# A change to a kernel

A Trainium2 kernel in raw Bass. Each change is traced through the code before it is run; then its result is given, and at the end why.

## The inputs

From the reference program:

~~~python
D_MODEL = 1024
BATCH = 1
SEQ = 128
DEPTH = 2
DEC_BATCH = 1
DEC_SEQ = 256
PAST_LEN = 128
GRID_W = 64
HA = 4
DHA = 64
A_W = HA * 2 * DHA
POOL_WINDOWS = (2, 4, 8, 16)
POOL_G = 4
POOL_GC = 128
POOL_W = POOL_G * POOL_GC
HC = 8
KVC = 2
REPC = HC // KVC
DHC = 64
WINDOW = 128
C_W = HC * DHC
N_BRANCH = 3
BRANCH_W = 512
QBLK = 128
SPLITS = (A_W, A_W, A_W, POOL_W, C_W, KVC * DHC, KVC * DHC)
IN_W = sum(SPLITS)
ROPE_BASE = 10000.0
ROT_HALF = 32
D_FF = 2816
N_EXP = 8
TOP_K = 2
D_FF_E = 1408
N_DENSE = (DEPTH + 1) // 2
N_MOE = DEPTH // 2
EPS = 1e-6
NEG_INF = -1e30
kernel_name = "hybrid_diffusion_prefix_step"
F32 = jnp.float32
_drawn_inputs = setup_inputs
def setup_inputs(seed: int = 0) -> dict:
    key = jax.random.key(seed)
    ks = iter(jax.random.split(key, 40))
    def nrm(shape, scale=1.0):
        return jax.random.normal(next(ks), shape, F32) * scale
    def gain(shape):
        return 1.0 + nrm(shape, 0.05)
    D = D_MODEL
    return {
        "x_prompt": nrm((BATCH, SEQ, D)),
        "x_sample": nrm((DEC_BATCH, DEC_SEQ, D)),
        "cache_diff_k": nrm((DEC_BATCH, DEPTH, PAST_LEN, HA, 2, DHA)),
        "cache_diff_v": nrm((DEC_BATCH, DEPTH, PAST_LEN, HA, 2 * DHA)),
        "cache_win_k": nrm((DEC_BATCH, DEPTH, PAST_LEN, KVC, DHC)),
        "cache_win_v": nrm((DEC_BATCH, DEPTH, PAST_LEN, KVC, DHC)),
        "c": nrm((DEC_BATCH, D)),
        "c_ctx": nrm((D,)),
        "w_ada": nrm((DEPTH, D, 6 * D), 0.5 * D ** -0.5),
        "b_ada": nrm((DEPTH, 6 * D), 0.01),
        "norm1_g": gain((DEPTH, D)),
        "norm2_g": gain((DEPTH, D)),
        "w_in": nrm((DEPTH, D, IN_W), D ** -0.5),
        "w_gate": nrm((DEPTH, D, N_BRANCH * D), D ** -0.5),
        "lam_p": nrm((DEPTH, 4, DHA), 0.1),
        "subln_g": gain((DEPTH, 2 * DHA)),
        "w_pool": nrm((DEPTH, POOL_G, POOL_GC, POOL_GC), POOL_GC ** -0.5),
        "pool_scale": gain((DEPTH, POOL_W)),
        "sink": nrm((DEPTH, HC), 0.5),
        "w_branch": nrm((DEPTH, N_BRANCH, BRANCH_W, D), BRANCH_W ** -0.5),
        "w_out": nrm((DEPTH, D, D), D ** -0.5),
        "w_ff_gate": nrm((N_DENSE, D, D_FF), D ** -0.5),
        "w_ff_up": nrm((N_DENSE, D, D_FF), D ** -0.5),
        "w_ff_down": nrm((N_DENSE, D_FF, D), D_FF ** -0.5),
        "w_router": nrm((N_MOE, D, N_EXP), D ** -0.5),
        "w_ex_gate": nrm((N_MOE, N_EXP, D, D_FF_E), D ** -0.5),
        "w_ex_up": nrm((N_MOE, N_EXP, D, D_FF_E), D ** -0.5),
        "w_ex_down": nrm((N_MOE, N_EXP, D_FF_E, D), D_FF_E ** -0.5),
        "final_g": gain((D,)),
    }
def setup_inputs(seed=0):
    import zlib
    import numpy as np
    out = dict(_drawn_inputs(seed))
    spreads = {}
    factors = {'cache_win_k': 3.122,
     'cache_win_v': 3.073,
     'b_ada': 2.898,
     'subln_g': 4.454,
     'pool_scale': 4.079,
     'sink': 22.681,
     'norm2_g': 2.674}
    for name, (base, spread) in spreads.items():
        noise = np.random.default_rng([zlib.crc32(name.encode()), seed]).standard_normal(out[name].shape)
        drawn = base * np.exp(spread * noise) if base else spread * noise
        out[name] = __import__('jax').numpy.asarray(drawn.astype(out[name].dtype))
    for name, factor in factors.items():
        out[name] = (out[name] * factor).astype(out[name].dtype)
    return out
~~~

## The kernel

This version passes the check below. Parts that the changes do not touch are left out, as marked.

~~~python
import math
from contextlib import ExitStack
import numpy as np
import concourse.bass as bass
from concourse import mybir
F32 = mybir.dt.float32
F32R = mybir.dt.float32r
ALU = mybir.AluOpType
ACT = mybir.ActivationFunctionType
X = mybir.AxisListType.X
P = 128
D = 1024
KD = D // P
DEPTH = 2
BLK = 3
T = BLK * P
# ... lines 17 to 23 left out
IN_W = 3 * A_COLS + 512 + HC * DHC + 2 * KVC * DHC
D_FF = 2816
F_U = 1408
# ... lines 27 to 32 stand in the diff
ORDER = (1, 0, 2)
N_MIX = N_WIN + 3 * 6 + 4
GU = KF
DOWN = ((0, 1), (2, 3), (4, 5), (6, 7), (8,), (9,), (10,))
UNIT = GU + len(DOWN)
assert N_MIX % RING == 0 and UNIT % RING == 0
BASE = (0, N_MIX + N_HALF * UNIT)
# ... lines 40 to 43 left out
N_ADA = 6 * D // P
ADA_RING = 2
R_BADA, R_N1, R_N2, R_PS, R_SUB, R_C, R_CTX, R_FIN, R_END = 0, 48, 56, 64, 68, 69, 77, 85, 93
SH1, SC1, G1, SH2, SC2, G2 = (8 * i for i in range(6))
def shape_constants():
    ident = np.eye(P, dtype=np.float32)
# ... lines 50 to 69 left out
    rope = np.zeros((P, 2, 2, 32), np.float32)
    for b in range(2):
        a = ang[b * P:(b + 1) * P].reshape(P, 32)
# ... lines 73 to 82 stand in the diff
    with ctx:
        top = [(nc.sbuf_base + 31) // 32 * 32]
        sb_end = nc.sbuf_base + nc.sbuf_bytes_remaining
        def at(name, cols, offset, dt=F32, shape=None):
            return nc.alloc_sbuf_tensor_at(name, [P] + list(shape or [cols]), dt, offset=offset)
        def place(name, shape, dt=F32):
            n = int(np.prod(shape)) * 4
            t = nc.alloc_sbuf_tensor_at(name, [P] + list(shape), dt, offset=top[0])
            top[0] += (n + 31) // 32 * 32
            return t
        def sem(name):
            return ctx.enter_context(nc.semaphore(name))
# ... lines 95 to 100 stand in the diff
        hlo = place("hlo", [KD, T], F32R)
        scratch_at = top[0]
        macc = place("macc", [KD, T])
        gbuf_at = top[0]
# ... lines 105 to 111 stand in the diff
        ones = place("ones", [P])
        epsc = place("epsc", [1])
        wpool = place("wpool", [4, P])
# ... lines 115 to 117 left out
        mods = place("mods", [DEPTH, N_ADA, 2])
# ... lines 119 to 121 left out
        nsink = place("nsink", [DEPTH, HC])
        lamp = place("lamp", [DEPTH, 2])
        neglam = place("neglam", [DEPTH])
# ... lines 125 to 130 stand in the diff
        qTA = place("qTA", [4, T])
        kTA = place("kTA", [4, 512])
        qTC = place("qTC", [4, T])
# ... lines 134 to 146 left out
        xtok = at("xtok", BLK * D, scratch_at, shape=[BLK, D])
        poolm = at("poolm", POOL_COLS, scratch_at, shape=[4, T + 2 * P])
        hidhi = at("hidhi", KF * T, shared, F32R, [KF, T])
# ... lines 150 to 156 stand in the diff
        assert top[0] <= sb_end, (top[0], sb_end)
        assert shared + 2 * KF * T * 4 + 6144 <= sb_end
        ident = cst[:, 0:P]
# ... lines 160 to 162 left out
        ps = ctx.enter_context(nc.psum_tensor("ps", [P, 8, 512], F32))
        def pair(g):
            return ps[:, 2 * g:2 * g + 2, 0:T]
        raw_in = [sem(f"raw_in{j}") for j in range(RING)]
        hi_done, lo_done, mm_done = sem("hi_done"), sem("lo_done"), sem("mm_done")
# ... lines 168 to 172 left out
        sq_done, ssq_done, xn_done, hf_done = sem("sq_done"), sem("ssq_done"), sem("xn_done"), sem("hf_done")
# ... lines 174 to 176 left out
        poolm_in, kv_out = sem("poolm_in"), sem("kv_out")
        pool_mm, pool_ev, pooly_mm = sem("pool_mm"), sem("pool_ev"), sem("pooly_mm")
        s_done, nmax_done, e_done, p_done = sem("s_done"), sem("nmax_done"), sem("e_done"), sem("p_done")
        tp_done, pt_evac, pv_done, o_evac = sem("tp_done"), sem("pt_evac"), sem("pv_done"), sem("o_evac")
        osq_done, oss_done, on_done = sem("osq_done"), sem("oss_done"), sem("on_done")
# ... lines 182 to 188 stand in the diff
        rms_done, orms_done = sem("rms_done"), sem("orms_done")
        lam_done, lam_sums, chain_p = sem("lam_done"), sem("lam_sums"), sem("chain_p")
        rt_sub, rt_exp, wrout_in = sem("rt_sub"), sem("rt_exp"), sem("wrout_in")
# ... lines 192 to 210 left out
        def _(sp):
            def halves(n, dst, src, axis_cols=None):
                if n >= RING:
                    sp.wait_ge(lo_done, n - RING + 1)
                for i in range(2):
                    sp.dma_start(dst[i], src[i]).then_inc(raw_in[n % RING], 16)
            def k_by_cols(n, w, k, c0, width):
                d = raw[:, n % RING, 0:k * width].rearrange("p (k c) -> p k c", k=k)
                s = w.rearrange("(k p) c -> p k c", p=P)[:, :, c0:c0 + width]
# ... lines 220 to 225 stand in the diff
                    n = l * N_ADA + j
                    if n >= ADA_RING:
                        sp.wait_ge(ada_used, n - ADA_RING + 1)
                    sp.dma_start(ada[:, n % ADA_RING], w[:, :, j * P:(j + 1) * P]).then_inc(ada_in[n % ADA_RING], 16)
            sp.dma_start(cst[:, :], const[:, 0:C_POOL]).then_inc(init_in, 16)
# ... lines 231 to 245 left out
            for l in range(DEPTH):
                for s in range(N_WIN):
                    k_by_cols(BASE[l] + s, a["w_in"][l], KD, 256 * s, 256)
                for o, br in enumerate(ORDER):
                    for half in range(2):
                        for j in range(2):
                            k_by_cols(gate_slot(l, o, half, j), a["w_gate"][l], KD,
                                      br * D + 512 * half + 256 * j, 256)
# ... lines 254 to 287 stand in the diff
            pool.memset(ones[:, :], 1.0).then_inc(ones_set, 1)
            def layer_loads(l):
                if l == 0:
                    pool.wait_ge(v_ev, 2)
                    pool.wait_ge(lam_done, DEPTH)
# ... lines 293 to 304 left out
                pool.dma_start(poolm[:, :, :].rearrange("p g c -> p (g c)"), const[:, C_POOL:C_POOL + POOL_COLS]).then_inc(poolm_in, 16)
            layer_loads(0)
# ... lines 307 to 312 stand in the diff
                pe.matmul(out, s[0], m[0], start=first, stop=False, **kw)
                pe.matmul(out, s[0], m[1], start=False, stop=False, **kw)
                return pe.matmul(out, s[1], m[0], start=False, stop=last, **kw)
# ... lines 316 to 470 left out
            def out_projection(l):
                pe.wait_ge(merged_ready, l + 1)
                pe.wait_ge(gate_evac, 12 * (l + 1))
                for j in range(4):
                    n = out_slot(l, j)
                    pe.wait_ge(lo_done, n + 1)
                    if j >= 2:
# ... lines 478 to 502 stand in the diff
                    for s in range(GU):
                        pe.wait_ge(lo_done, u * UNIT + (n0 + s + 1))
                        if s == 1:
                            pe.wait_ge(unit_done, u + u0)
# ... lines 507 to 543 left out
            for l in range(DEPTH):
# ... lines 545 to 549 left out
                branch(l, 1)
                attention(l, 1)
# ... lines 552 to 560 stand in the diff
                for k in range(KD):
                    mm = pe.transpose(ps[:, 2 * b + k // 4, (k % 4) * P:(k % 4 + 1) * P],
# ... lines 563 to 565 left out
        def _(act):
            copy = ACT.Copy
# ... lines 568 to 576 left out
            def modulate(i):
# ... lines 578 to 580 left out
                for k in range(KD):
                    for v, t in ((0, slice(P, T)), (1, slice(0, P))):
                        act.activation(macc[:, k, t], macc[:, k, t], ACT.Identity,
# ... lines 584 to 589 stand in the diff
                g = s % 2
                src = ps[:, 2 * g:2 * g + 2, :].rearrange("p a c -> p (a c)")[:, 0:BLK * 256].rearrange(
# ... lines 592 to 700 left out
            def units(l):
                n0 = BASE[l] + N_MIX
                h0 = 0 if l == 0 else N_HALF * GU
                with act.Fori(0, N_HALF if l == 0 else N_EXP) as u:
                    def unit_hi(s):
                        act.wait_ge(raw_in[s % RING], u * (32 * UNIT // RING) + 32 * ((n0 + s) // RING + 1))
                        act.wait_ge(mm_done, u * UNIT + (n0 + s - RING + 1))
                        used = len(DOWN[s - GU]) * D if GU <= s < UNIT else SLOT
                        act.activation(whi[:, s % RING, 0:used], raw[:, s % RING, 0:used], copy).then_inc(hi_done, 1)
                    for s in range(UNIT):
                        unit_hi(s + 2)
                        if s < GU:
                            act.wait_ge(mm_done, u * UNIT + (n0 + s + 1))
# ... lines 714 to 719 stand in the diff
            act.activation(cols[:, :, :], ps[:, 4, 0:256].rearrange("p (l c) -> p l c", l=2)[:, :, 0:R_END],
                           copy).then_inc(v_ev, 1)
            act.wait_ge(v_ev, 1)
            act.activation(silc[:, :, :], cols[:, 0, R_C:R_FIN].rearrange("p (v k) -> p v k", v=2),
                           ACT.Silu).then_inc(silc_ready, 1)
# ... lines 725 to 729 left out
            for l in range(DEPTH):
# ... lines 731 to 755 left out
                act.wait_ge(merge_done, 6 * (l + 1))
                act.activation(hhi[:, :, :], macc[:, :, :], copy).then_inc(mh_done, 1)
                for j in range(4):
                    hi(out_slot(l, j + 2))
# ... lines 760 to 772 stand in the diff
                act.activation(macc[:, k, :], macc[:, k, :], copy, scale=cols[:, 0, R_FIN + k:R_FIN + k + 1]
                               ).then_inc(chain_m, 1)
            for b in range(BLK):
# ... lines 776 to 779 left out
                dst = y_prompt[0] if b == 0 else y_sample[0, (b - 1) * P:b * P]
# ... lines 781 to 784 left out
        def _(dve):
            count = [0]
            def link(ins):
                count[0] += 1
                ins.then_inc(chain_v, 1)
                dve.wait_ge(chain_v, count[0])
            def lo(n):
                dve.wait_ge(hi_done, n + 1)
                dve.tensor_tensor(wlo[:, n % RING, :], raw[:, n % RING, :], whi[:, n % RING, :].bitcast(F32),
                                  ALU.subtract).then_inc(lo_done, 1)
            def normalise(i):
                dve.wait_ge(rms_done, i + 1)
# ... lines 797 to 803 stand in the diff
            def modulations(l):
                dve.wait_ge(ada_read, 1 + l * N_ADA // 2)
# ... lines 806 to 892 left out
            def residual(l, n, j):
                dve.wait_ge(mm_done, n + 1)
                for c in range(2):
                    m = 2 * j + c
                    for v, t in ((0, slice(P, T)), (1, slice(0, P))):
                        x = dve.scalar_tensor_tensor(xT[:, m, t], ps[:, 2 * (n % 2) + c, t], mods[:, l, G1 + m, v:v + 1],
# ... lines 899 to 927 stand in the diff
                per = 2 + (l == 1)
                c0 = 0 if l == 0 else N_HALF * GU * 2
                with dve.Fori(0, N_HALF if l == 0 else N_EXP) as u:
                    def unit_lo(s):
                        used = len(DOWN[s - GU]) * D if GU <= s < UNIT else SLOT
                        dve.wait_ge(hi_done, u * UNIT + (n0 + s + 1))
                        dve.tensor_tensor(wlo[:, s % RING, 0:used], raw[:, s % RING, 0:used],
                                          whi[:, s % RING, 0:used].bitcast(F32), ALU.subtract).then_inc(lo_done, 1)
                    def hop(ins, s, i):
                        ins.then_inc(chain_u, 1)
                        dve.wait_ge(chain_u, u * (GU * per) + (c0 + s * per + i))
                    for s in range(UNIT):
                        unit_lo(s + 2)
                        if s < GU:
                            dve.wait_ge(sil_done, u * GU + (h0 + s + 1))
                            hop(dve.tensor_tensor(val[:, s % 2, :], sil[:, s % 2, :], ps[:, 2 * (s % 2) + 1, 0:T], ALU.mult), s, 1)
                            if l == 1:
                                hop(dve.tensor_tensor(val[:, s % 2, :], val[:, s % 2, :], gbc[:, bass.ds(u, 1), :].rearrange("p a t -> p (a t)"), ALU.mult), s, 2)
                            hop(dve.tensor_copy(hidhi[:, s, :], val[:, s % 2, :]), s, per)
                            dve.tensor_tensor(hidlo[:, s, :], val[:, s % 2, :], hidhi[:, s, :].bitcast(F32),
                                              ALU.subtract).then_inc(hid_done, 1)
                    dve.wait_ge(mm_done, u * UNIT + (n0 + UNIT))
                    for m in range(KD):
                        for v, t, src in ((0, slice(P, T), ps[:, 2 + m // 2, (m % 2) * 256:(m % 2 + 1) * 256]),
                                          (1, slice(0, P), ps[:, 6 + m // 4, (m % 4) * P:(m % 4 + 1) * P])):
                            x = dve.scalar_tensor_tensor(xT[:, m, t], src, mods[:, l, G2 + m, v:v + 1], xT[:, m, t],
                                                         ALU.mult, ALU.add)
                    x.then_inc(unit_done, 1)
# ... lines 956 to 967 left out
            for l in range(DEPTH):
# ... lines 969 to 988 left out
                dve.tensor_tensor(hlo[:, :, :], macc[:, :, :], hhi[:, :, :].bitcast(F32), ALU.subtract).then_inc(merged_ready, 1)
                for j in range(4):
                    lo(out_slot(l, j + 2))
                    residual(l, out_slot(l, j), j)
# ... lines 993 to 1001 stand in the diff
        "sink", "w_branch", "w_out", "w_ff_gate", "w_ff_up", "w_ff_down", "w_router", "w_ex_gate", "w_ex_up",
        "w_ex_down", "final_g"]
# ... lines 1004 to 1014 left out
    const = shape_constants()
# ... lines 1016 to 1021 left out
~~~

## The check

Each version is built for the chip and then run in the instruction-level simulator with its race detector on. The run must end, and the outputs must be finite and agree with the reference within bounds. A version can fail by a data race, a semaphore race, a deadlock, NaN or inf, wrong values, a read of memory that it has not written, or a refusal by the build. The simulator fills memory that was never written with NaN and refuses most reads of bytes that still belong to an earlier tile. The race detector takes semaphore waits and drains, with what follows from them, as order. Queue order serves between TensorE's matmuls and transposes, except in the row-tile case below; on another engine it does not order a compute instruction's write after an earlier compute instruction's read, whatever the distance. It also counts as data races, when nothing orders them, two engines on one PSUM bank and 32-partition quadrant, reads included; two matmuls from different row tiles of one tiling mode into one bank and quadrant; and two Pool instructions in which different Q7 cores both read or both write the same 16 partitions, the cores being counted from each operand's start partition. A wait on an engine's compute instruction covers its earlier compute instructions. Most reads of SBUF or PSUM bytes last written under another tensor's name are refused, padding included.

## Change 1, to the kernel above

~~~diff
--- before.py
+++ after.py
@@ -27,6 +27,9 @@
 KF = F_U // P
 N_EXP = 8
 N_HALF = D_FF // F_U
+CAP = 160
+MAX_ROUNDS = -(-T // CAP)
+CW = KD * CAP
 RING = 3
 SLOT = 16 * P
 N_WIN = IN_W // 256
@@ -73,10 +76,15 @@
         rope[:, b, 0], rope[:, b, 1] = np.cos(a), np.sin(a)
     tri = np.zeros((P, 8, 8), np.float32)
     tri[:] = (np.arange(8)[None, :] < np.arange(8)[:, None])
+    before = (q[:, None] < q[None, :]).astype(np.float32)
+    slots = np.broadcast_to(np.arange(CAP, dtype=np.float32), (P, CAP))
+    slot_of_row = np.stack([q, q + P], 1).astype(np.float32)
     return np.concatenate([ident, mask.reshape(P, 256), rope.reshape(P, 128), tri.reshape(P, 64),
-                           pool.reshape(P, -1)], 1).astype(np.float32)
+                           pool.reshape(P, -1), before, slots, slot_of_row], 1).astype(np.float32)
 C_MASK, C_ROPE, C_TRI, C_POOL = 128, 384, 512, 576
 POOL_COLS = 4 * (T + 2 * P)
+C_SLOT = C_POOL + POOL_COLS
+SLOT_COLS = P + CAP + 2
 def prefix_step_kernel(nc, a, outs, const):
     y_prompt, y_sample, new_dk, new_dv, new_wk, new_wv = outs
     ctx = ExitStack()
@@ -95,6 +103,7 @@
         raw = place("raw", [RING, SLOT])
         whi = place("whi", [RING, SLOT], F32R)
         wlo = place("wlo", [RING, SLOT], F32R)
+        ada_at = top[0]
         ada = place("ada", [ADA_RING, KD, P])
         xT = place("xT", [KD, T])
         hhi = place("hhi", [KD, T], F32R)
@@ -105,7 +114,9 @@
         gbuf = place("gbuf", [4, T])
         oraw_at = top[0]
         oraw = place("oraw", [4, T])
+        ohi_at = top[0]
         ohi = place("ohi", [4, T], F32R)
+        olo_at = top[0]
         olo = place("olo", [4, T], F32R)
         rstd = place("rstd", [T])
         cst = place("cst", [C_POOL])
@@ -125,6 +136,11 @@
         small = place("small", [2, 10])
         rsm = place("rsm", [BLK, 16])
         gates = place("gates", [BLK, N_EXP])
+        posx = place("posx", [BLK, N_EXP + 1])
+        gwx = place("gwx", [BLK, N_EXP + 1])
+        gws = place("gws", [2, 2])
+        rounds = nc.alloc_sbuf_tensor_at("rounds", [P, 1], mybir.dt.int32, offset=top[0])
+        top[0] += 32
         shared = top[0]
         vtok = place("vtok", [BLK, 640])
         utok = place("utok", [BLK, 512])
@@ -150,7 +166,21 @@
         hidlo = at("hidlo", KF * T, shared + KF * T * 4, F32R, [KF, T])
         sil = at("sil", 2 * T, shared + 2 * KF * T * 4, shape=[2, T])
         val = at("val", 2 * T, shared + 2 * KF * T * 4 + 3072, shape=[2, T])
-        gbc = at("gbc", N_EXP * T, scratch_at, shape=[N_EXP, T])
+        prow = at("prow", N_EXP * T, scratch_at, shape=[N_EXP, T])
+        gat = at("gat", BLK * CAP + 96, ohi_at, F32R)
+        sct = at("sct", 2 * T, ohi_at + 2304, F32R, [2, T])
+        xgh = at("xgh", CW, olo_at, F32R)
+        ysb = at("ysb", CW + 96, oraw_at)
+        yhi = at("yhi", 2 * D, ada_at, F32R, [2, D])
+        ehh = at("ehh", KF * CAP, shared, F32R, [KF, CAP])
+        ehl = at("ehl", KF * CAP, shared + 4 * KF * CAP, F32R, [KF, CAP])
+        xgl = at("xgl", CW, shared + 8 * KF * CAP, F32R)
+        ylo = at("ylo", 2 * D, shared + 8 * KF * CAP + 4 * CW, F32R, [2, D])
+        esil = at("esil", 2 * CAP, gbuf_at + 1536, shape=[2, CAP])
+        evalu = at("evalu", 2 * CAP, gbuf_at + 1536 + 8 * CAP, shape=[2, CAP])
+        slotc = at("slotc", SLOT_COLS, gbuf_at + 1536 + 16 * CAP)
+        assert 1536 + 16 * CAP + 4 * SLOT_COLS <= 4 * 4 * T and 2304 + 8 * T <= 4 * 4 * T
+        htok = [x[:, :, :].rearrange("p k t -> p (k t)").rearrange("p (b d) -> p b d", b=BLK) for x in (hhi, hlo)]
         yout = at("yout", BLK * D, shared, shape=[BLK, D])
         rcmp = at("rcmp", 2 * BLK * 64, gbuf_at, shape=[2, BLK, 64])
         rope_t = at("rope_t", 256, oraw_at, shape=[2, 128])
@@ -182,7 +212,14 @@
         oh_done, o_ready = sem("oh_done"), sem("o_ready")
         gate_evac, merge_done = sem("gate_evac"), sem("merge_done")
         mh_done, merged_ready, out_evac = sem("mh_done"), sem("merged_ready"), sem("out_evac")
-        rt_done, gates_ready, gb_done, gbc_ready = sem("rt_done"), sem("gates_ready"), sem("gb_done"), sem("gbc_ready")
+        rt_done, gates_ready, sel_ready = sem("rt_done"), sem("gates_ready"), sem("sel_ready")
+        h2_tr, h2_hi, h2_lo, slotc_in, pos_mm = sem("h2_tr"), sem("h2_hi"), sem("h2_lo"), sem("slotc_in"), sem("pos_mm")
+        pos_ready, prow_mm, prow_ready, exp_init = sem("pos_ready"), sem("prow_mm"), sem("prow_ready"), sem("exp_init")
+        gat_ready, gather_done, xgh_done, xg_ready = sem("gat_ready"), sem("gather_done"), sem("xgh_done"), sem("xg_ready")
+        esil_done, ehid_done, ysb_done, gws_moved = sem("esil_done"), sem("ehid_done"), sem("ysb_done"), sem("gws_moved")
+        yt_done, yh_done, yl_done = sem("yt_done"), sem("yh_done"), sem("yl_done")
+        sc_done, sc_evac, sct_ready, round_done = sem("sc_done"), sem("sc_evac"), sem("sct_ready"), sem("round_done")
+        chain_e = sem("chain_e")
         sil_done, hid_done, unit_done = sem("sil_done"), sem("hid_done"), sem("unit_done")
         y_tr, y_ev, y_out = sem("y_tr"), sem("y_ev"), sem("y_out")
         chain_v, chain_u, chain_m = sem("chain_v"), sem("chain_u"), sem("chain_m")
@@ -220,6 +257,19 @@
                 halves(n, [d[:, 0:k // 2], d[:, k // 2:k]], [s[:, 0:k // 2], s[:, k // 2:k]])
                 if n - 2 in GATES:
                     modulation(1, PER_GATE * GATES.index(n - 2), PER_GATE)
+            def unit_slot(w, s):
+                j = s % RING
+                if s < GU:
+                    d = raw[:, j, :].rearrange("p (w k c) -> p w k c", w=2, k=KD)
+                    pieces = [(d[:, i], w[i][:, :, s * P:(s + 1) * P]) for i in range(2)]
+                else:
+                    f = DOWN[s - GU]
+                    d = raw[:, j, 0:len(f) * D].rearrange("p (k c) -> p k c", c=D)
+                    h = D // 2
+                    pieces = [(d[:, :, i * h:(i + 1) * h], w[2][:, f[0]:f[-1] + 1, i * h:(i + 1) * h])
+                              for i in range(2)]
+                for dst, src in pieces:
+                    sp.dma_start(dst, src).then_inc(raw_in[j], 16)
             def modulation(l, first, count):
                 w = a["w_ada"][l].rearrange("(k p) c -> p k c", p=P)
                 for j in range(first, first + count):
@@ -254,34 +304,31 @@
                         k_by_cols(branch_slot(l, o, half), a["w_branch"][l, br], 4, 512 * half, 512)
                 for j in range(4):
                     k_by_cols(out_slot(l, j), a["w_out"][l], KD, 256 * j, 256)
-                n0 = BASE[l] + N_MIX
-                with sp.Fori(0, N_HALF if l == 0 else N_EXP) as u:
-                    if l == 0:
-                        wg = a["w_ff_gate"][0][:, bass.ds(u * F_U, F_U)]
-                        wu = a["w_ff_up"][0][:, bass.ds(u * F_U, F_U)]
-                        wd = a["w_ff_down"][0][bass.ds(u * F_U, F_U), :]
-                    else:
-                        wg, wu, wd = (a[f"w_ex_{x}"][0, bass.ds(u, 1)].rearrange("e k c -> (e k) c")
-                                      for x in ("gate", "up", "down"))
-                    wg, wu, wd = (w.rearrange("(k p) c -> p k c", p=P) for w in (wg, wu, wd))
+                if l == 0:
+                    n0 = BASE[l] + N_MIX
+                    with sp.Fori(0, N_HALF) as u:
+                        w = [x.rearrange("(k p) c -> p k c", p=P) for x in (
+                            a["w_ff_gate"][0][:, bass.ds(u * F_U, F_U)], a["w_ff_up"][0][:, bass.ds(u * F_U, F_U)],
+                            a["w_ff_down"][0][bass.ds(u * F_U, F_U), :])]
+                        for s in range(UNIT):
+                            sp.wait_ge(lo_done, u * UNIT + (n0 + s - RING + 1))
+                            unit_slot(w, s)
+            n0 = BASE[1] + N_MIX
+            def expert(e):
+                return [a[f"w_ex_{x}"][0, e].rearrange("(k p) c -> p k c", p=P) if isinstance(e, int) else
+                        a[f"w_ex_{x}"][0, bass.ds(e, 1)].rearrange("e (k p) c -> p (e k) c", p=P)
+                        for x in ("gate", "up", "down")]
+            for s in range(RING):
+                sp.wait_ge(lo_done, n0 + s - RING + 1)
+                unit_slot(expert(0), s)
+            sp.wait_ge(pos_ready, 1)
+            n_rounds = sp.value_load(rounds[0:1, 0:1], min_val=1, max_val=MAX_ROUNDS)
+            with sp.Fori(0, n_rounds) as r:
+                with sp.Fori(0, N_EXP) as e:
+                    w, after = expert(e), expert(sp.snap((e + 1) % N_EXP, min_val=0, max_val=N_EXP - 1))
                     for s in range(UNIT):
-                        j = s % RING
-                        sp.wait_ge(lo_done, u * UNIT + (n0 + s - RING + 1))
-                        if s < GU:
-                            d = raw[:, j, :].rearrange("p (w k c) -> p w k c", w=2, k=KD)
-                            pieces = [(d[:, 0], wg[:, :, s * P:(s + 1) * P]), (d[:, 1], wu[:, :, s * P:(s + 1) * P])]
-                        else:
-                            f = DOWN[s - GU]
-                            d = raw[:, j, 0:len(f) * D].rearrange("p (k c) -> p k c", c=D)
-                            h = D // 2
-                            pieces = [(d[:, :, i * h:(i + 1) * h], wd[:, f[0]:f[-1] + 1, i * h:(i + 1) * h])
-                                      for i in range(2)]
-                        for dst, src in pieces:
-                            sp.dma_start(dst, src).then_inc(raw_in[j], 16)
-            for s in range(2):
-                n = BASE[1] + N_MIX + N_EXP * UNIT + s
-                halves(n, [raw[:, n % RING, i * 8:(i + 1) * 8] for i in range(2)],
-                       [a["w_router"][0, i * P:(i + 1) * P, :] for i in range(2)])
+                        sp.wait_ge(lo_done, r * (N_EXP * UNIT) + e * UNIT + (n0 + s + 1))
+                        unit_slot(w if s + RING < UNIT else after, (s + RING) % UNIT)
         @block.gpsimd
         def _(pool):
             pool.memset(epsc[:, :], EPS)
@@ -307,6 +354,8 @@
             pool.dma_start(wrout[:, :, :], a["w_router"][0].rearrange("(k p) e -> p k e", p=P)).then_inc(wrout_in, 16)
             pool.wait_ge(unit_done, 1 + N_HALF)
             layer_loads(1)
+            pool.wait_ge(merge_done, 6 * DEPTH)
+            pool.dma_start(slotc[:, :], const[:, C_SLOT:C_SLOT + SLOT_COLS]).then_inc(slotc_in, 16)
         @block.tensor
         def _(pe):
             def mm3(out, s, m, first, last, **kw):
@@ -478,25 +527,118 @@
                         pe.wait_ge(out_evac, 4 * l + j - 1)
                     wide(l, n, slot(n, KD), (hhi, hlo))
             def router():
-                pe.wait_ge(hf_done, 4)
+                pe.wait_ge(chain_m, 16 * 4)
                 pe.wait_ge(wrout_in, 16)
                 for b in range(BLK):
                     for k in range(KD):
                         mm = pe.matmul(ps[:, 6, b * N_EXP:(b + 1) * N_EXP], macc[:, k, b * P:(b + 1) * P],
                                        wrout[:, k, :], start=(k == 0), stop=(k == KD - 1))
                 mm.then_inc(rt_done, 1)
-                pe.wait_ge(gates_ready, 1)
-                pe.wait_ge(out_evac, 8)
+                for b in range(BLK):
+                    for k in range(KD):
+                        mm = pe.transpose(ps[:, 2 * b + k // 4, (k % 4) * P:(k % 4 + 1) * P],
+                                          macc[:, k, b * P:(b + 1) * P], ident)
+                mm.then_inc(h2_tr, 1)
+                pe.wait_ge(sel_ready, 1)
+                pe.wait_ge(slotc_in, 16)
+                for b in range(BLK):
+                    for c in range(b):
+                        pe.matmul(ps[:, 6, b * N_EXP:(b + 1) * N_EXP], ones[:, :], rsm[:, c, 0:8],
+                                  start=(c == 0), stop=False)
+                    pe.matmul(ps[:, 6, b * N_EXP:(b + 1) * N_EXP], slotc[:, 0:P], rsm[:, b, 0:8], start=(b == 0), stop=True)
+                for b in range(BLK):
+                    mm = pe.matmul(ps[:, 6, 24:32], ones[:, :], rsm[:, b, 0:8], start=(b == 0), stop=(b == BLK - 1))
+                mm.then_inc(pos_mm, 1)
+                pe.wait_ge(pos_ready, 1)
+                pe.wait_ge(h2_lo, 1)
                 for e in range(N_EXP):
                     for b in range(BLK):
-                        mm = pe.matmul(ps[:, e, b * P:(b + 1) * P], gates[:, b, e:e + 1].to_broadcast([P, P]),
+                        mm = pe.matmul(ps[:, e, b * P:(b + 1) * P], posx[:, b, e:e + 1].to_broadcast([P, P]),
                                        ident, start=True, stop=True)
-                mm.then_inc(gb_done, 1)
-                pe.wait_ge(gbc_ready, 1)
+                mm.then_inc(prow_mm, 1)
+                pe.wait_ge(prow_ready, 1)
+            def gather(weights):
+                for m in range(KD):
+                    for i, h in enumerate(htok):
+                        for b in range(BLK):
+                            mm = pe.matmul(ps[:, 2 + m // 3, (m % 3) * CAP:(m % 3 + 1) * CAP], h[:, b, m * P:(m + 1) * P],
+                                           gat[:, b * CAP:(b + 1) * CAP], start=(i + b == 0), stop=(i + b == BLK))
+                for c in range(2):
+                    for b in range(BLK):
+                        mm = pe.matmul(ps[:, 4, 2 * CAP + c:2 * CAP + c + 1],
+                                       gat[:, b * CAP + c * P:b * CAP + c * P + P].bitcast(F32), weights(b),
+                                       start=(b == 0), stop=(b == BLK - 1))
+                mm.then_inc(gather_done, 1)
+            def y_transposes(part, q4):
+                tail, half = part // 2, part % 2
+                for i in range(4):
+                    m = 4 * half + i
+                    mm = pe.transpose(ps[:, (2, 3, 4, 2)[part], i * P:(i + 1) * P],
+                                      ysb[:, m * CAP + tail * P:m * CAP + tail * P + P], ident)
+                mm.then_inc(yt_done, 1)
+            def scatter(m):
+                for i, (y, c) in enumerate(((yhi, 0), (ylo, 0), (yhi, 1), (ylo, 1))):
+                    mm = pe.matmul(ps[:, 2 + m % 3, 0:T], y[:, c, m * P:(m + 1) * P], sct[:, c, :],
+                                   start=(i == 0), stop=(i == 3))
+                mm.then_inc(sc_done, 1)
+            def scatter_steps(s, q):
+                if s == 1:
+                    pe.wait_ge(ysb_done, q + 1)
+                    y_transposes(0, q)
+                    y_transposes(1, q)
+                if s == 2:
+                    y_transposes(2, q)
+                if s == 3:
+                    pe.wait_ge(yl_done, 4 * q + 1)
+                    y_transposes(3, q)
+                if 4 <= s < 8:
+                    if s == 4:
+                        pe.wait_ge(yl_done, 4 * q + 4)
+                        pe.wait_ge(sct_ready, q + 1)
+                    for m in (2 * s - 8, 2 * s - 7):
+                        if m >= 3:
+                            pe.wait_ge(sc_evac, 8 * q + (m - 2))
+                        scatter(m)
+            def experts():
+                n0 = BASE[1] + N_MIX
+                n_rounds = pe.value_load(rounds[0:1, 0:1], min_val=1, max_val=MAX_ROUNDS)
+                pe.wait_ge(gat_ready, 1)
+                gather(lambda b: gwx[:, b, 0:1])
+                with pe.Fori(0, n_rounds) as r:
+                    with pe.Fori(0, N_EXP) as e:
+                        q = r * N_EXP + e
+                        pe.wait_ge(xg_ready, q + 1)
+                        for s in range(GU):
+                            pe.wait_ge(lo_done, q * UNIT + (n0 + s + 1))
+                            if s >= 2:
+                                pe.wait_ge(ehid_done, q * GU + (s - 1))
+                            w = [x[:, s % RING, :].rearrange("p (w k c) -> p w k c", w=2, k=KD) for x in (whi, wlo)]
+                            for j in range(2):
+                                for k in range(KD):
+                                    mm = mm3(ps[:, s % 2, j * CAP:(j + 1) * CAP], [y[:, j, k, :] for y in w],
+                                             [y[:, k * CAP:(k + 1) * CAP] for y in (xgh, xgl)], k == 0, k == KD - 1)
+                            mm.then_inc(mm_done, 1)
+                            scatter_steps(s, q)
+                        pe.wait_ge(sc_evac, 8 * q + 8)
+                        pe.wait_ge(gat_ready, q + 2)
+                        gather(lambda b: gwx[:, b, bass.ds(e + 1, 1)])
+                        for i, f in enumerate(DOWN):
+                            s = GU + i
+                            pe.wait_ge(lo_done, q * UNIT + (n0 + s + 1))
+                            pe.wait_ge(ehid_done, q * GU + GU)
+                            w = [x[:, s % RING, 0:len(f) * D].rearrange("p (k c) -> p k c", c=D) for x in (whi, wlo)]
+                            for c, kf in enumerate(f):
+                                for m in range(KD):
+                                    mm = mm3(ps[:, 5 + m // 3, (m % 3) * CAP:(m % 3 + 1) * CAP],
+                                             [y[:, c, m * P:(m + 1) * P] for y in w],
+                                             [y[:, kf, :] for y in (ehh, ehl)], kf == 0 and m % 3 == 0, kf == KF - 1,
+                                             skip_group_check=True)
+                            mm.then_inc(mm_done, 1)
+                for s in range(1, 8):
+                    scatter_steps(s, n_rounds * N_EXP)
             def units(l):
                 n0 = BASE[l] + N_MIX
-                h0 = 0 if l == 0 else N_HALF * GU
-                u0 = 1 + (0 if l == 0 else N_HALF)
+                h0, u0 = 0, 1
                 pe.wait_ge(h_ready, 2 * l + 2)
                 pe.wait_ge(out_evac, 4 * (l + 1))
                 with pe.Fori(0, N_HALF if l == 0 else N_EXP) as u:
@@ -552,9 +694,11 @@
                 branch(l, 2)
                 out_projection(l)
                 sum_squares(2 * l + 1)
-                if l == 1:
+                if l == 0:
+                    units(l)
+                else:
                     router()
-                units(l)
+                    experts()
             sum_squares(2 * DEPTH)
             pe.wait_ge(chain_m, 16 * 2 * DEPTH + KD)
             for b in range(BLK):
@@ -584,6 +728,8 @@
                                        scale=amul[:, l, which, k, v:v + 1],
                                        bias=mods[:, l, sh + k, v:v + 1]).then_inc(chain_m, 1)
                 act.wait_ge(chain_m, 16 * (i + 1))
+                if i == 3:
+                    return
                 act.activation(hhi[:, :, :], macc[:, :, :], copy).then_inc(hf_done, 1)
             def input_evac(l, s):
                 act.wait_ge(mm_done, BASE[l] + s + 1)
@@ -714,6 +860,52 @@
                             if s >= 2:
                                 act.wait_ge(hid_done, u * GU + (h0 + s - 1))
                             act.activation(sil[:, s % 2, :], ps[:, 2 * (s % 2), 0:T], ACT.Silu).then_inc(sil_done, 1)
+            def y_high(part):
+                rows = slice(0, P if part < 2 else CAP - P)
+                act.activation(yhi[rows, part // 2, (part % 2) * 512:(part % 2 + 1) * 512],
+                               ps[rows, (2, 3, 4, 2)[part], :], copy, scale=gws[rows, 0, part // 2:part // 2 + 1]
+                               ).then_inc(yh_done, 1)
+            def y_steps(s, q):
+                for part in {1: (0, 1), 2: (2,), 3: (3,)}.get(s, ()):
+                    act.wait_ge(yt_done, 4 * q + (part + 1))
+                    y_high(part)
+            def gathered(q, first=False):
+                act.wait_ge(gather_done, q + 2) if not first else act.wait_ge(gather_done, 1)
+                act.activation(gws[:, 0, :], gws[:, 1, :], copy).then_inc(gws_moved, 1)
+                act.activation(xgh[:, 0:6 * CAP].rearrange("p (a c) -> p a c", a=2), ps[:, 2:4, 0:3 * CAP], copy)
+                act.activation(xgh[:, 6 * CAP:CW], ps[:, 4, 0:2 * CAP], copy)
+                act.wait_ge(gws_moved, q + 2) if not first else act.wait_ge(gws_moved, 1)
+                act.activation(gws[:, 1, :], ps[:, 4, 2 * CAP:2 * CAP + 2], copy).then_inc(xgh_done, 1)
+            def experts():
+                n0 = BASE[1] + N_MIX
+                act.wait_ge(pos_ready, 1)
+                n_rounds = act.value_load(rounds[0:1, 0:1], min_val=1, max_val=MAX_ROUNDS)
+                act.wait_ge(exp_init, 1)
+                gathered(0, first=True)
+                with act.Fori(0, n_rounds) as r:
+                    with act.Fori(0, N_EXP) as e:
+                        q = r * N_EXP + e
+                        for s in range(UNIT):
+                            n = s + 2
+                            act.wait_ge(raw_in[n % RING], q * (32 * UNIT // RING) + 32 * ((n0 + n) // RING + 1))
+                            act.wait_ge(mm_done, q * UNIT + (n0 + n - RING + 1))
+                            used = len(DOWN[n - GU]) * D if GU <= n < UNIT else SLOT
+                            act.activation(whi[:, n % RING, 0:used], raw[:, n % RING, 0:used], copy).then_inc(hi_done, 1)
+                            if s < GU:
+                                act.wait_ge(mm_done, q * UNIT + (n0 + s + 1))
+                                if s >= 2:
+                                    act.wait_ge(ehid_done, q * GU + (s - 1))
+                                act.activation(esil[:, s % 2, :], ps[:, s % 2, 0:CAP], ACT.Silu).then_inc(esil_done, 1)
+                            y_steps(s, q)
+                            if s == GU:
+                                gathered(q)
+                        act.wait_ge(mm_done, q * UNIT + (n0 + UNIT))
+                        act.activation(ysb[:, 0:6 * CAP].rearrange("p (a c) -> p a c", a=2), ps[:, 5:7, 0:3 * CAP], copy)
+                        act.activation(ysb[:, 6 * CAP:CW], ps[:, 7, 0:2 * CAP], copy).then_inc(ysb_done, 1)
+                for s in range(1, 4):
+                    y_steps(s, n_rounds * N_EXP)
+                act.wait_ge(raw_in[2], n_rounds * (N_EXP * UNIT // RING * 32) + 32 * (n0 // RING + 1))
+                act.wait_ge(sc_evac, n_rounds * (8 * N_EXP) + 8)
             act.wait_ge(x_tr, 1)
             act.activation(xT[:, :, :], ps[:, :, 0:T], copy).then_inc(x_ev, 1)
             act.wait_ge(v_tr, 1)
@@ -760,13 +952,17 @@
                 act.wait_ge(out_evac, 4 * (l + 1))
                 square(2 * l + 1)
                 modulate(2 * l + 1)
-                if l == 1:
+                if l == 0:
+                    units(l)
+                else:
+                    act.wait_ge(h2_tr, 1)
+                    act.activation(htok[0].rearrange("p b d -> p (b d)"), ps[:, 0:6, :].rearrange("p a c -> p (a c)"), copy
+                                   ).then_inc(h2_hi, 1)
                     act.wait_ge(rt_sub, 1)
-                    act.activation(rsm[:, :, 8:16], rsm[:, :, 0:8], ACT.Exp).then_inc(rt_exp, 1)
-                    act.wait_ge(gb_done, 1)
-                    act.activation(gbc[:, :, :], ps[:, :, 0:T], copy).then_inc(gbc_ready, 1)
-                units(l)
-            act.wait_ge(unit_done, 1 + N_HALF + N_EXP)
+                    act.activation(rsm[:, :, 8:16], rsm[:, :, 8:16], ACT.Exp).then_inc(rt_exp, 1)
+                    act.wait_ge(prow_mm, 1)
+                    act.activation(prow[:, :, :], ps[:, :, 0:T], copy).then_inc(prow_ready, 1)
+                    experts()
             square(2 * DEPTH)
             act.wait_ge(xn_done, 5)
             for k in range(KD):
@@ -797,7 +993,7 @@
                 link(dve.reciprocal(rstd[:, :], rstd[:, :]))
                 dve.tensor_tensor(macc[:, :, :], xT[:, :, :], rstd[:, :].unsqueeze(1).to_broadcast([P, KD, T]),
                                   ALU.mult).then_inc(xn_done, 1)
-                if i < 2 * DEPTH:
+                if i < 3:
                     dve.wait_ge(hf_done, i + 1)
                     dve.tensor_tensor(hlo[:, :, :], macc[:, :, :], hhi[:, :, :].bitcast(F32),
                                       ALU.subtract).then_inc(h_ready, 1)
@@ -899,29 +1095,124 @@
                                                      xT[:, m, t], ALU.mult, ALU.add)
                 x.then_inc(out_evac, 1)
             def router():
-                lg = rsm[:, :, 0:8]
+                dve.memset(ysb[:, :], 0.0)
+                dve.memset(gws[:, :, :], 0.0)
+                dve.memset(gat[:, :].bitcast(F32), 0.0)
+                dve.memset(yhi[:, :, :].bitcast(F32), 0.0)
+                dve.memset(ylo[:, :, :].bitcast(F32), 0.0)
+                link(dve.memset(sct[:, :, :].bitcast(F32), 0.0))
+                dve.tensor_copy(gws[:, 0, :], gws[:, 1, :]).then_inc(exp_init, 1)
                 dve.wait_ge(rt_done, 1)
+                lg, ex, sel = rsm[:, :, 8:16], rsm[:, :, 8:16], rsm[:, :, 0:8]
                 link(dve.tensor_copy(lg, ps[:, 6, 0:BLK * 8].rearrange("p (b e) -> p b e", b=BLK)))
                 mx = small[:, 0, 0:BLK]
                 for b in range(BLK):
-                    mine = rsm[:, b, 0:8].unsqueeze(2).to_broadcast([P, 8, 8])
-                    other = rsm[:, b, 0:8].unsqueeze(1).to_broadcast([P, 8, 8])
+                    mine = lg[:, b, :].unsqueeze(2).to_broadcast([P, 8, 8])
+                    other = lg[:, b, :].unsqueeze(1).to_broadcast([P, 8, 8])
                     gt = rcmp[:, 0, b, :].rearrange("p (e j) -> p e j", e=8)
                     eq = rcmp[:, 1, b, :].rearrange("p (e j) -> p e j", e=8)
                     dve.tensor_tensor(gt, other, mine, ALU.is_gt)
                     link(dve.tensor_tensor(eq, other, mine, ALU.is_equal))
                     link(dve.tensor_tensor(eq, eq, tri.rearrange("p (e j) -> p e j", e=8), ALU.mult))
                     link(dve.tensor_tensor(gt, gt, eq, ALU.add))
-                    link(dve.tensor_reduce(gates[:, b, :], gt, X, ALU.add))
-                    link(dve.tensor_scalar(gates[:, b, :], gates[:, b, :], 1.5, None, ALU.is_lt))
+                    link(dve.tensor_reduce(sel[:, b, :], gt, X, ALU.add))
+                dve.tensor_scalar(sel, sel, 1.5, None, ALU.is_lt).then_inc(sel_ready, 1)
                 link(dve.tensor_reduce(mx, lg, X, ALU.max))
                 dve.tensor_tensor(lg, lg, mx.unsqueeze(2).to_broadcast([P, BLK, 8]), ALU.subtract).then_inc(rt_sub, 1)
+                dve.wait_ge(h2_hi, 1)
+                dve.tensor_tensor(htok[1].rearrange("p b d -> p (b d)"), ps[:, 0:6, :].rearrange("p a c -> p (a c)"),
+                                  htok[0].rearrange("p b d -> p (b d)").bitcast(F32), ALU.subtract).then_inc(h2_lo, 1)
+                dve.wait_ge(pos_mm, 1)
+                pos = ps[:, 6, 0:BLK * 8].rearrange("p (b e) -> p b e", b=BLK)
+                dve.tensor_reduce(small[:, 1, 0:1], ps[:, 6, 24:32], X, ALU.max)
+                link(dve.scalar_tensor_tensor(posx[:, :, 0:8], pos, 1.0, sel, ALU.add, ALU.mult))
+                link(dve.tensor_scalar(posx[:, :, 0:8], posx[:, :, 0:8], -1.0, None, ALU.add))
+                dve.tensor_scalar(posx[:, :, 8:9], posx[:, :, 0:1], -float(CAP), None, ALU.add)
+                for i in range(1, MAX_ROUNDS):
+                    dve.tensor_scalar(small[:, 1, 1 + i:2 + i], small[:, 1, 0:1], float(i * CAP), None, ALU.is_gt)
+                link(dve.memset(small[:, 1, 1:2], 1.0))
+                link(dve.tensor_reduce(small[:, 1, 8:9], small[:, 1, 1:1 + MAX_ROUNDS], X, ALU.add))
+                dve.tensor_copy(rounds[:, :], small[:, 1, 8:9]).then_inc(pos_ready, 1)
+                dve.wait_ge(pos_ready, 1)
+                gather_matrix(lambda b: posx[:, b, 0:1])
                 dve.wait_ge(rt_exp, 1)
-                link(dve.tensor_tensor(gates[:, :, :], gates[:, :, :], rsm[:, :, 8:16], ALU.mult))
-                link(dve.tensor_reduce(mx, gates[:, :, :], X, ALU.add))
+                g8 = gwx[:, :, 0:8]
+                link(dve.tensor_tensor(g8, ex, sel, ALU.mult))
+                link(dve.tensor_reduce(mx, g8, X, ALU.add))
                 link(dve.reciprocal(mx, mx))
-                dve.tensor_tensor(gates[:, :, :], gates[:, :, :], mx.unsqueeze(2).to_broadcast([P, BLK, 8]),
-                                  ALU.mult).then_inc(gates_ready, 1)
+                link(dve.tensor_tensor(g8, g8, mx.unsqueeze(2).to_broadcast([P, BLK, 8]), ALU.mult))
+                dve.tensor_copy(gwx[:, :, 8:9], gwx[:, :, 0:1]).then_inc(gates_ready, 1)
+            def gather_matrix(pos):
+                for b in range(BLK):
+                    x = dve.tensor_scalar(gat[:, b * CAP:(b + 1) * CAP], slotc[:, P:P + CAP], pos(b), None, ALU.is_equal)
+                x.then_inc(gat_ready, 1)
+            def y_low(s, q):
+                for part in {1: (0, 1), 2: (2,), 3: (3,)}.get(s, ()):
+                    rows = slice(0, P if part < 2 else CAP - P)
+                    c = slice((part % 2) * 512, (part % 2 + 1) * 512)
+                    dve.wait_ge(yh_done, 4 * q + (part + 1))
+                    dve.scalar_tensor_tensor(ylo[rows, part // 2, c], ps[rows, (2, 3, 4, 2)[part], :],
+                                             gws[rows, 0, part // 2:part // 2 + 1],
+                                             yhi[rows, part // 2, c].bitcast(F32), ALU.mult, ALU.subtract
+                                             ).then_inc(yl_done, 1)
+            def scattered(s, q):
+                if 4 <= s < 8:
+                    for m in (2 * s - 8, 2 * s - 7):
+                        dve.wait_ge(sc_done, 8 * q + (m + 1))
+                        for v, t in ((0, slice(P, T)), (1, slice(0, P))):
+                            x = dve.scalar_tensor_tensor(xT[:, m, t], ps[:, 2 + m % 3, t], mods[:, 1, G2 + m, v:v + 1],
+                                                         xT[:, m, t], ALU.mult, ALU.add)
+                        x.then_inc(sc_evac, 1)
+            def gathered_low(wait):
+                wait()
+                dve.tensor_tensor(xgl[:, 0:6 * CAP].rearrange("p (a c) -> p a c", a=2), ps[:, 2:4, 0:3 * CAP],
+                                  xgh[:, 0:6 * CAP].rearrange("p (a c) -> p a c", a=2).bitcast(F32), ALU.subtract)
+                dve.tensor_tensor(xgl[:, 6 * CAP:CW], ps[:, 4, 0:2 * CAP], xgh[:, 6 * CAP:CW].bitcast(F32),
+                                  ALU.subtract).then_inc(xg_ready, 1)
+            def experts():
+                n0 = BASE[1] + N_MIX
+                n_rounds = dve.value_load(rounds[0:1, 0:1], min_val=1, max_val=MAX_ROUNDS)
+                dve.memset(small[:, 0, 0:1], 0.0).then_inc(ysb_done, 1)
+                dve.memset(small[:, 0, 1:2], 0.0).then_inc(sct_ready, 1)
+                gathered_low(lambda: dve.wait_ge(xgh_done, 1))
+                with dve.Fori(0, n_rounds) as r:
+                    with dve.Fori(0, N_EXP) as e:
+                        q = r * N_EXP + e
+                        dve.wait_ge(gather_done, q + 1)
+                        gather_matrix(lambda b: posx[:, b, bass.ds(e + 1, 1)])
+                        for s in range(UNIT):
+                            n = s + 2
+                            used = len(DOWN[n - GU]) * D if GU <= n < UNIT else SLOT
+                            dve.wait_ge(hi_done, q * UNIT + (n0 + n + 1))
+                            dve.tensor_tensor(wlo[:, n % RING, 0:used], raw[:, n % RING, 0:used],
+                                              whi[:, n % RING, 0:used].bitcast(F32), ALU.subtract).then_inc(lo_done, 1)
+                            if s < GU:
+                                dve.wait_ge(esil_done, q * GU + (s + 1))
+                                dve.tensor_tensor(evalu[:, s % 2, :], esil[:, s % 2, :], ps[:, s % 2, CAP:2 * CAP],
+                                                  ALU.mult).then_inc(chain_e, 1)
+                                dve.wait_ge(chain_e, q * (2 * GU) + (2 * s + 1))
+                                dve.tensor_copy(ehh[:, s, :], evalu[:, s % 2, :]).then_inc(chain_e, 1)
+                                dve.wait_ge(chain_e, q * (2 * GU) + (2 * s + 2))
+                                dve.tensor_tensor(ehl[:, s, :], evalu[:, s % 2, :], ehh[:, s, :].bitcast(F32),
+                                                  ALU.subtract).then_inc(ehid_done, 1)
+                            y_low(s, q)
+                            scattered(s, q)
+                            if s == 8:
+                                for c in range(2):
+                                    x = dve.tensor_scalar(sct[:, c, :], prow[:, bass.ds(e, 1), :].rearrange("p a t -> p (a t)"),
+                                                          slotc[:, P + CAP + c:P + CAP + c + 1], None, ALU.is_equal)
+                                x.then_inc(sct_ready, 1)
+                            if s == GU:
+                                gathered_low(lambda: dve.wait_ge(xgh_done, q + 2))
+                    dve.wait_ge(gat_ready, r * N_EXP + (N_EXP + 1))
+                    dve.wait_ge(sct_ready, r * N_EXP + (N_EXP + 1))
+                    dve.tensor_scalar(posx[:, :, :], posx[:, :, :], -float(CAP), None, ALU.add)
+                    dve.tensor_scalar(slotc[:, P + CAP:P + CAP + 2], slotc[:, P + CAP:P + CAP + 2], float(CAP), None,
+                                      ALU.add).then_inc(round_done, 1)
+                    dve.wait_ge(round_done, r + 1)
+                for s in range(1, 8):
+                    y_low(s, n_rounds * N_EXP)
+                    scattered(s, n_rounds * N_EXP)
             def units(l):
                 n0 = BASE[l] + N_MIX
                 h0 = 0 if l == 0 else N_HALF * GU
@@ -993,9 +1284,11 @@
                 if l == 0:
                     modulations(1)
                 normalise(2 * l + 1)
-                if l == 1:
+                if l == 0:
+                    units(l)
+                else:
                     router()
-                units(l)
+                    experts()
             normalise(2 * DEPTH)
 _INS = ["x_prompt", "x_sample", "cache_diff_k", "cache_diff_v", "cache_win_k", "cache_win_v", "c", "c_ctx",
         "w_ada", "b_ada", "norm1_g", "norm2_g", "w_in", "w_gate", "lam_p", "subln_g", "w_pool", "pool_scale",
~~~

### Trace

1. The diff in order.
   - Constants CAP=160, MAX_ROUNDS=3, CW=1280. The const tail gains `before`, `slots`, `slot_of_row`, 290 columns.
   - New SBUF posx, gwx, gws, rounds. Aliases prow on macc; gat, sct on ohi; xgh on olo; ysb on oraw; yhi on ada; ehh, ehl, xgl, ylo in shared; esil, evalu, slotc in gbuf. gbc goes.
   - New semaphores; gates_ready stays, gb_done and gbc_ready go.
   - SP: unit_slot, then a runtime round loop around the expert loop.
   - Pool: slotc DMA.
   - PE: router rewritten (banks 0-7), gather (2-4), y_transposes (2-4), scatter (2-4), experts (0-1 up, 5-7 down).
   - ACT: htok high, Exp in place, prow, gathered, y_high, ysb.
   - DVE: memsets, selection, positions, gather_matrix, gwx weights, experts.

2. Alias sizes. gat is 576 columns, 2304 bytes, and sct starts at 2304 and ends at 5376 of 6144. ysb is 1376*4 = 5504 of 6144; xgh is 5120. yhi is 8192 bytes, exactly ada's. rcmp takes 1536 bytes of gbuf; esil and evalu take 2560 more; slotc runs 4096 to 5256. Nothing overlaps a neighbour.

3. Are these aliases written under the new name before a read? gat, sct, ysb, yhi, ylo and gws are memset whole in the DVE router. gather's stationary slice for b=2, c=1 spans 448 to 576, and its tail of 96 is covered by that memset. ysb's largest slice ends at 7*160+128+128 = 1376, inside its memset. xgh and xgl are written whole by the gathered evacuations. Ordering of the `shared` memsets behind the cache-output DMAs lies in lines left out.

4. Router PSUM. rt_done ends the logits in bank 6; DVE copies them and later raises sel_ready, which PE awaits before writing positions there. The transposes fill banks 0-5; ACT reads on h2_tr, DVE on h2_hi. Before the prow matmuls PE waits `pos_ready` and `h2_lo`; DVE's two bank 6 reads precede pos_ready. Then `pe.wait_ge(prow_ready, 1)` stands before gather touches banks 2-4. The PSUM side is ordered.

5. Rounds arithmetic. posx is position for a selected row, -1 otherwise. small[1,1:4] holds 1, count>160, count>320, and their sum is 1 to 3. posx column 8 is column 0 minus 160, the next round's expert 0. After a round all posx fall by 160 and both slot rows rise by 160, so prow compares correctly.

6. Removed block: the old PE router held `pe.wait_ge(gates_ready, 1)`, which ordered reads of the gate weights behind DVE. The weights now live in gwx. Who awaits them? The printed writes come late in the DVE router:
   `gather_matrix(lambda b: posx[:, b, 0:1])`, whose last op raises gat_ready to 1;
   `dve.wait_ge(rt_exp, 1)`;
   `link(dve.tensor_tensor(g8, ex, sel, ALU.mult))`, then the reduction, reciprocal and scaling of g8;
   `dve.tensor_copy(gwx[:, :, 8:9], gwx[:, :, 0:1]).then_inc(gates_ready, 1)`.
   The PE reader is in experts: `pe.wait_ge(gat_ready, 1)` then `gather(lambda b: gwx[:, b, 0:1])`, whose six last matmuls take gwx[:, b, 0:1] as moving operand.
   gat_ready reaches 1 before any gwx write has issued.

7. Could another wait order it? PE's waits up to there are h2_lo, pos_ready, prow_ready and gat_ready. h2_lo and pos_ready come from DVE before gather_matrix. prow_ready comes from ACT, which waited rt_sub and prow_mm; ACT's Exp precedes it, but that is an input of gwx, not its write. The second gat_ready increment follows gwx in DVE order, but it needs `dve.wait_ge(gather_done, q + 1)` with q=0, raised by this same gather, so the value is exactly 1 at the read. gates_ready appears in no printed wait of the new code, and both relevant PE functions are printed whole. Nothing orders the read of gwx column 0 after its write.

8. Does timing hide it? PE has 24 prow matmuls, ACT's large evacuation and 48 gather matmuls before the gwx read, whereas DVE has three comparisons and five small operations. The data probably arrives in time, so values may well come out right. The Trainium skill's architecture page says that engines run in parallel and synchronise only through semaphores; elapsed time is no order for the detector.

9. Later gathers. At q=0 PE waits `gat_ready, q + 2` = 2, which comes after all gwx writes in DVE's stream, so e+1 = 1 to 8 are ordered. Only the first gather is bare.

10. Expert loop counts. SP refills after lo_done n0+s+1 with slot s+3; ACT's hi works on s+2; UNIT=18 is a multiple of RING=3, so the slots hold. At q=0 `ysb_done` and `sct_ready` are 1 from the two DVE memsets, so PE's s=1 and s=4 waits pass. ACT's later ysb_done needs mm_done of the whole unit. At q=7 the wait is sc_evac 64, which the eight passes supply. No cycle shows.

11. Bank reuse there. y parts use banks 2, 3, 4, 2; part 3 waits yl_done 4q+1. scatter cycles banks 2-4, waiting sc_evac from m=3 on. gather waits sc_evac 8q+8. Banks 5-7 are rewritten by the next unit only after `ysb_done, q + 1` at s=1. In down, `kf == 0 and m % 3 == 0` clears each bank's bits once, matching the PSUM page of the Trainium skill on `first_mm`; other columns overwrite first.

12. gws: ACT copies row 1 to row 0 after gather_done q+2, which follows sc_evac and so DVE's y_low reads. sct is rewritten at s=8, after all eight sc_done. These are closed.

13. Weighing. One fault stands on every schedule: PE's first gather reads gwx with no wait behind DVE's writes of it, since gat_ready is raised earlier and gates_ready is awaited by nobody. A read of unwritten gwx is possible only if DVE lags, which the timing makes unlikely. The forecast is that the race detector reports a data race on gwx.

Verdict before the run: it fails with a data race (chance of passing: 5 in 100).

### Result

The version failed with a data race.

~~~text
RaceCondition: Single-core race (core 0)
READ(gwx_80) without proper synchronization with prior op WRITE(gwx_80) which is DVE instruction #803, but this READ is only synchronized with DVE instructions through #799.
Prior Instruction I-12067 : DVE TensorTensor wait:S[chain_v]>=291 out=[dt.float32@gwx_80_set:[[27, 128], [9, 3], [1, 8]]] in=[dt.float32@gwx_80_set:[[27, 128], [9, 3], [1, 8]], dt.float32@small_76_set:[[20, 128], [1, 3], [0, 8]]] op=AluOpType.mult  update:S[chain_v]++1
Current Instruction I-7976 :  PE Matmult out=[dt.float32@ps_set+2368:[[4096, 128], [1, 1]]] in=[dt.float32@gwx_80_set:[[27, 128], [1, 1]], dt.float32@gat_107_set:[[576, 128], [1, 128]]] start_tensor_calc=True stop_tensor_calc=False tile_size=(128, 128) tile_position=(0, 0) 
~~~

## Trying a fix

Steps 6 and 7 found it: DVE #803, writing `gwx_80`, is the scaling of `g8`; PE's I-7976, `gather`'s weight matmul, is synchronized only through #799, behind `gat_ready` 1. PE needs a wait on `gates_ready`; placed in `experts`, it leaves router matmuls free.

~~~diff
--- before.py
+++ after.py
@@ -604,4 +604,5 @@
                 n_rounds = pe.value_load(rounds[0:1, 0:1], min_val=1, max_val=MAX_ROUNDS)
                 pe.wait_ge(gat_ready, 1)
+                pe.wait_ge(gates_ready, 1)
                 gather(lambda b: gwx[:, b, 0:1])
                 with pe.Fori(0, n_rounds) as r:
~~~

`gates_ready` rises on the copy into column 8, after every other `gwx` write, so the first gather is ordered behind all of them. DVE reaches that copy through `rt_exp`, which ACT raises without needing the gather, so no cycle forms. Later gathers already wait for `gat_ready` 2 or more. The remaining risk is a fault in the expert rounds that this race hid; the printed counts and bank reuse show none. Chance of passing: 84 in 100.

The patched version passed the check.

The patched version passed: with PE waiting on `gates_ready`, the race on `gwx` is gone and no second fault showed in the simulator; it was not run on a chip. The patch cures the fault. It gives up one overlap: the first gather's 48 token matmuls, which read no weights, now wait too. A wait just before the six weight matmuls of that first call would spare them; it was not run.

## Why change 1 failed

The deciding rule is that engines are ordered only through semaphores, and that a wait on an engine's compute instruction covers that instruction and that engine's earlier compute ones, none of its later ones. The first half is the architecture page's in the Trainium skill, and the check applies both.

In the passing kernel the weights were in `gates`, and `pe.wait_ge(gates_ready, 1)` stood before PE's read. A chip has the same unordered read; whether stale weights would actually be read depends on timing, which was not run.

The trace in hindsight. The forecast was right, and for the right cause. Step 6 decided it, by following `gates_ready` from the removed wait to an increment that nobody awaits; step 7 then closed the other paths.

Step 7 has one false list: "PE's waits up to there are h2_lo, pos_ready, prow_ready and gat_ready". The printed code also waits `chain_m`, `wrout_in`, `sel_ready` and `slotc_in`; `sel_ready` is DVE's, raised before `gather_matrix`, so the conclusion stands.

Step 3 left the `shared` ordering to unseen lines. The pass of the patched version settles that doubt in the simulator, and with it the no-cycle claim of step 10. The read of unwritten `gwx` of step 13 was not seen: the report names DVE's write as the prior op.

To carry over. When a change removes a wait on a compute producer, check that each cross-engine read of what it produced still stands, directly or through a chain of waits, behind a count that the producer raises only with its last write of the bytes read or with a later compute instruction or drain. That count may be on the old semaphore or on another. A compute instruction's increment that nobody awaits any more is a sign to look, not a fault by itself.
